# Sync engine step loop: the wait that precedes the per-step load of a weight unit

A Trainium2 kernel in raw Bass, reviewed for correctness before it was run.

## The reference

~~~python
import math
import jax, jax.numpy as jnp
from jax import lax
import numpy as np
D_MODEL = 1024
BATCH = 1
SEQ = 4096
DEPTH = 1
A_HEADS = 8
A_KV_HEADS = 2
A_HEAD_DIM = 64
A_WIDTH = A_HEADS * A_HEAD_DIM
A_KV_WIDTH = A_KV_HEADS * A_HEAD_DIM
WINDOW = 128
BLOCK = 128
ROPE_THETA = 500000.0
ROPE_DIM = A_HEAD_DIM // 4
B_HEADS = 4
B_KEY_DIM = 64
B_VAL_DIM = 128
B_KEY_WIDTH = B_HEADS * B_KEY_DIM
B_WIDTH = B_HEADS * B_VAL_DIM
B_GATE_RANK = 16
B_GATE_TEMP = 16.0
B_CHUNK = 64
NORM_EPS = 1e-6
NEG_BIG = -1e30
IN_SPLITS = (A_WIDTH, A_KV_WIDTH, A_KV_WIDTH, A_WIDTH,
             B_KEY_WIDTH, B_KEY_WIDTH, B_WIDTH, B_WIDTH, B_GATE_RANK,
             D_MODEL, D_MODEL)
D_IN = 2 * A_WIDTH + 2 * A_KV_WIDTH + 2 * B_KEY_WIDTH + 2 * B_WIDTH + B_GATE_RANK + 2 * D_MODEL
kernel_name = "hybrid_swa_sink_gla_gated_merge"
def rms_norm(x, g):
    xf = x.astype(jnp.float32)
    y = xf * lax.rsqrt(jnp.mean(xf * xf, axis=-1, keepdims=True) + NORM_EPS)
    return (y * g.astype(jnp.float32)).astype(x.dtype)
def partial_rope(t, positions):
    half = ROPE_DIM // 2
    inv_freq = jnp.exp(-math.log(ROPE_THETA) * jnp.arange(half, dtype=jnp.float32) * (2.0 / ROPE_DIM))
    ang = positions.astype(jnp.float32)[..., None] * inv_freq
    cos = jnp.cos(ang)[:, :, None, :]
    sin = jnp.sin(ang)[:, :, None, :]
    tr = t[..., :ROPE_DIM].astype(jnp.float32)
    t1, t2 = tr[..., :half], tr[..., half:]
    rot = jnp.concatenate([t1 * cos - t2 * sin, t2 * cos + t1 * sin], axis=-1)
    return jnp.concatenate([rot.astype(t.dtype), t[..., ROPE_DIM:]], axis=-1)
def sliding_window_gqa_sinks(q, k, v, sinks):
    b, s = q.shape[0], q.shape[1]
    nb = s // BLOCK
    grp = A_HEADS // A_KV_HEADS
    qb = q.reshape(b, nb, BLOCK, A_KV_HEADS, grp, A_HEAD_DIM).astype(jnp.float32)
    kb = k.reshape(b, nb, BLOCK, A_KV_HEADS, A_HEAD_DIM).astype(jnp.float32)
    vb = v.reshape(b, nb, BLOCK, A_KV_HEADS, A_HEAD_DIM).astype(jnp.float32)
    def with_prev(t):
        prev = jnp.pad(t[:, :-1], ((0, 0), (1, 0), (0, 0), (0, 0), (0, 0)))
        return jnp.concatenate([prev, t], axis=2)
    kw, vw = with_prev(kb), with_prev(vb)
    scores = jnp.einsum('bnqhgd,bnkhd->bnhgqk', qb, kw) * (A_HEAD_DIM ** -0.5)
    qi = jnp.arange(BLOCK)[:, None]
    kj = jnp.arange(2 * BLOCK)[None, :] - BLOCK
    band = (kj <= qi) & (qi - kj < WINDOW)
    blk = jnp.arange(nb)[:, None, None]
    valid = band[None] & ((blk > 0) | (kj[None] >= 0))
    scores = jnp.where(valid[None, :, None, None], scores, NEG_BIG)
    sink = sinks.astype(jnp.float32).reshape(A_KV_HEADS, grp)[None, None, :, :, None, None]
    m = jnp.maximum(jnp.max(scores, axis=-1, keepdims=True), sink)
    p = jnp.exp(scores - m)
    denom = jnp.sum(p, axis=-1, keepdims=True) + jnp.exp(sink - m)
    probs = p / denom
    out = jnp.einsum('bnhgqk,bnkhd->bnqhgd', probs, vw)
    return out.reshape(b, s, A_WIDTH).astype(q.dtype)
def gla_chunked(q, k, v, log_a):
    b, s = q.shape[0], q.shape[1]
    nc = s // B_CHUNK
    def chunks(t):
        return t.astype(jnp.float32).reshape(b, nc, B_CHUNK, B_HEADS, t.shape[-1]).transpose(0, 3, 1, 2, 4)
    qc = chunks(q) * (B_KEY_DIM ** -0.5)
    kc, vc, gc = chunks(k), chunks(v), chunks(log_a)
    cum = jnp.cumsum(gc, axis=3)
    last = cum[:, :, :, -1:, :]
    mid = cum[:, :, :, B_CHUNK // 2 - 1:B_CHUNK // 2, :]
    attn = jnp.einsum('bhnid,bhnjd->bhnij', qc * jnp.exp(cum - mid), kc * jnp.exp(mid - cum))
    causal = jnp.tril(jnp.ones((B_CHUNK, B_CHUNK), dtype=bool))
    attn = jnp.where(causal, attn, 0.0)
    o_intra = jnp.einsum('bhnij,bhnjv->bhniv', attn, vc)
    inc = jnp.einsum('bhnjd,bhnjv->nbhdv', kc * jnp.exp(last - cum), vc)
    decay = jnp.exp(last[:, :, :, 0, :]).transpose(2, 0, 1, 3)
    def step(state, xs):
        dec, add = xs
        return dec[..., None] * state + add, state
    init = jnp.zeros((b, B_HEADS, B_KEY_DIM, B_VAL_DIM), jnp.float32)
    _, s_prev = lax.scan(step, init, (decay, inc))
    o_inter = jnp.einsum('bhnid,nbhdv->bhniv', qc * jnp.exp(cum), s_prev)
    o = (o_intra + o_inter).transpose(0, 2, 3, 1, 4)
    return o.reshape(b, s, B_HEADS, B_VAL_DIM)
def hybrid_layer(x, positions, g_in, w_in, w_alpha_up, b_alpha, attn_sinks, g_gla_norm,
                 w_out_a, w_out_b, w_o):
    b, s = x.shape[0], x.shape[1]
    h = rms_norm(x, g_in)
    proj = jnp.einsum('bsd,de->bse', h, w_in)
    split_points = np.cumsum(IN_SPLITS)[:-1].tolist()
    qa, ka, va, za, qb, kb, vb, zb, a_lr, gate_a, gate_b = jnp.split(proj, split_points, axis=-1)
    qa = partial_rope(qa.reshape(b, s, A_HEADS, A_HEAD_DIM), positions)
    ka = partial_rope(ka.reshape(b, s, A_KV_HEADS, A_HEAD_DIM), positions)
    va = va.reshape(b, s, A_KV_HEADS, A_HEAD_DIM)
    oa = sliding_window_gqa_sinks(qa, ka, va, attn_sinks) * jax.nn.silu(za)
    ya = jnp.einsum('bse,ed->bsd', oa, w_out_a)
    log_a = jax.nn.log_sigmoid(
        (jnp.einsum('bsr,re->bse', a_lr, w_alpha_up) + b_alpha).astype(jnp.float32)) / B_GATE_TEMP
    ob = gla_chunked(qb.reshape(b, s, B_HEADS, B_KEY_DIM),
                     kb.reshape(b, s, B_HEADS, B_KEY_DIM),
                     vb.reshape(b, s, B_HEADS, B_VAL_DIM),
                     log_a.reshape(b, s, B_HEADS, B_KEY_DIM))
    ob = ob * lax.rsqrt(jnp.mean(ob * ob, axis=-1, keepdims=True) + NORM_EPS)
    ob = (ob.reshape(b, s, B_WIDTH) * g_gla_norm.astype(jnp.float32)).astype(x.dtype) * jax.nn.silu(zb)
    yb = jnp.einsum('bse,ed->bsd', ob, w_out_b)
    merged = jax.nn.sigmoid(gate_a) * ya + jax.nn.sigmoid(gate_b) * yb
    return x + jnp.einsum('bsd,de->bse', merged, w_o)
def setup_inputs(seed: int = 0) -> dict:
    key = jax.random.key(seed)
    ks = jax.random.split(key, 12)
    nrm = jax.random.normal
    f32 = jnp.float32
    x = nrm(ks[0], (BATCH, SEQ, D_MODEL), f32)
    positions = jnp.broadcast_to(jnp.arange(SEQ, dtype=jnp.int32)[None, :], (BATCH, SEQ))
    g_in = 1.0 + 0.02 * nrm(ks[1], (DEPTH, D_MODEL), f32)
    w_in = nrm(ks[2], (DEPTH, D_MODEL, D_IN), f32) * D_MODEL ** -0.5
    w_alpha_up = nrm(ks[3], (DEPTH, B_GATE_RANK, B_KEY_WIDTH), f32) * B_GATE_RANK ** -0.5
    b_alpha = 0.1 * nrm(ks[4], (DEPTH, B_KEY_WIDTH), f32)
    attn_sinks = 0.5 * nrm(ks[5], (DEPTH, A_HEADS), f32)
    g_gla_norm = 1.0 + 0.02 * nrm(ks[6], (DEPTH, B_WIDTH), f32)
    w_out_a = nrm(ks[7], (DEPTH, A_WIDTH, D_MODEL), f32) * A_WIDTH ** -0.5
    w_out_b = nrm(ks[8], (DEPTH, B_WIDTH, D_MODEL), f32) * B_WIDTH ** -0.5
    w_o = nrm(ks[9], (DEPTH, D_MODEL, D_MODEL), f32) * D_MODEL ** -0.5
    g_final = 1.0 + 0.02 * nrm(ks[10], (D_MODEL,), f32)
    return {"x": x, "positions": positions, "g_in": g_in, "w_in": w_in,
            "w_alpha_up": w_alpha_up, "b_alpha": b_alpha, "attn_sinks": attn_sinks,
            "g_gla_norm": g_gla_norm, "w_out_a": w_out_a, "w_out_b": w_out_b,
            "w_o": w_o, "g_final": g_final}
def reference(x, positions, g_in, w_in, w_alpha_up, b_alpha, attn_sinks, g_gla_norm,
              w_out_a, w_out_b, w_o, g_final):
    h = x
    for layer in range(DEPTH):
        h = hybrid_layer(h, positions, g_in[layer], w_in[layer], w_alpha_up[layer], b_alpha[layer],
                         attn_sinks[layer], g_gla_norm[layer], w_out_a[layer], w_out_b[layer],
                         w_o[layer])
    return rms_norm(h, g_final)
_drawn_inputs = setup_inputs
def setup_inputs(seed=0):
    import zlib
    import numpy as np
    out = dict(_drawn_inputs(seed))
    spreads = {}
    factors = {'g_in': 4.035,
     'b_alpha': 4.176,
     'attn_sinks': 64.0,
     'g_gla_norm': 24.641,
     'g_final': 8.508}
    for name, (base, spread) in spreads.items():
        noise = np.random.default_rng([zlib.crc32(name.encode()), seed]).standard_normal(out[name].shape)
        drawn = base * np.exp(spread * noise) if base else spread * noise
        out[name] = __import__('jax').numpy.asarray(drawn.astype(out[name].dtype))
    for name, factor in factors.items():
        out[name] = (out[name] * factor).astype(out[name].dtype)
    return out
~~~

## The kernel before

This version passed the check below.

Parts that the change does not touch are left out, as marked.

~~~python
from contextlib import ExitStack
import numpy as np
import concourse.bass as bass
from concourse import mybir
ALU = mybir.AluOpType
ACT = mybir.ActivationFunctionType
AX = mybir.AxisListType
F32 = mybir.dt.float32
F16 = mybir.dt.float16
I32 = mybir.dt.int32
U32 = mybir.dt.uint32
RADD = bass.bass_isa.ReduceOp.add
P = 128
D = 1024
KT = D // P
SEQ = 4096
NBLK = SEQ // P
HEADS, KVH, HD = 8, 2, 64
GRP = HEADS // KVH
HALF = HD // 8
THETA = 500000.0
BH, BK, BV = 4, 64, 128
RANK = 16
CH = 64
EPS = 1e-6
NEG = -3e38
PSCALE = 2.0 ** 14
BIG_ARG = 40.0
MAGIC = 12582912.0
ROPE_OPS = 18
QC, KC, VC, ZAC = 0, 512, 640, 768
QBC, KBC, VBC, ZBC, ALC = 1280, 1536, 1792, 2304, 2816
NA = ALC + RANK
NCONST = 5
CHUNKS = [(c, min(c + 512, NA)) for c in range(0, NA, 512)]
NCH = len(CHUNKS)
GATE_U, OUT_U, WO_U, NU = 0, 2 * KT, 2 * KT + 8, 3 * KT + 8
GA, GB, OA, OB, WO = range(5)
MAT_UNITS = {GA: (0, KT), GB: (KT, KT), OA: (OUT_U, 4), OB: (OUT_U + 4, 4), WO: (WO_U, KT)}
PIECES = ([(m, j, q) for j in range(2) for m, n in ((GA, 2), (GB, 2), (OA, 1), (OB, 1)) for q in range(n)]
          + [(WO, j, q) for j in range(2) for q in range(2)])
PK = 4
# ... lines 43 to 55 left out
def hybrid_block(nc, x, positions, g_in, w_branch, w_units, w_alpha_up, b_alpha, attn_sinks, g_gla_norm,
                 g_final, out):
    with ExitStack() as ctx:
        def sb(name, shape, dt=F32, stack=ctx):
            return stack.enter_context(nc.sbuf_tensor(name, shape, dt))
        def sem(name):
            return ctx.enter_context(nc.semaphore(name))
        bank = [ctx.enter_context(nc.psum_tensor(f"bank{i}", [P, 512], F32)) for i in range(8)]
        hts = nc.dram_tensor("hts", [NBLK, P, 2 * KT * P], F16, kind="Internal").ap()
        ots = nc.dram_tensor("ots", [NBLK, P, 2 * D], F16, kind="Internal").ap()
# ... lines 66 to 88 left out
        GH, WA, OPER = 2 * KT * 2 * D, 2 * BH * D, 2 * KT * P
# ... lines 90 to 92 left out
        ob0 = weights[:, GH + WA + OPER:GH + WA + 2 * OPER].rearrange("p (a k t) -> p a k t", a=2, k=KT)
        s_usq = sem("unit_squares")
        s_pj = sem("projected")
        s_us = sem("unit_sums")
# ... lines 97 to 185 left out
        ACT_K, DVE_K = (0, 1), (2, 3)
        NP_ = len(PIECES)
        NPRE = 5
        def unit_scales(dve):
            dve.wait_ge(s_usq, NU)
            dve.tensor_reduce(usum[:, GA:GB + 1], usq[:, 0:OUT_U].rearrange("p (m k) -> p m k", k=KT),
                              AX.X, ALU.add).then_inc(s_us, 1)
# ... lines 193 to 207 left out
        with ExitStack() as actx:
# ... lines 209 to 288 left out
            tick = sa("tick", [P, 2])
            ang = proj[1][:, 0:256]
            turns = [proj[1][:, 256 * i:256 * (i + 1)] for i in range(1, 4)]
            pos_i = proj[1][:, 1024:1024 + NBLK].bitcast(I32)
            pos_f = proj[1][:, 1056:1056 + NBLK]
            wsq = sa("wsq", [P, NCH, KT])
            wsum = sa("wsum", [P, NCH])
            wall = sa("wall", [P, NCH])
            wpow = sa("wpow", [P, NCH])
            winv = sa("winv", [P, NCH])
            wgi = sa("wgi", [P, NCH, KT])
            s_raw = [[sem(f"raw_{e}_{half}") for half in ("first", "last")] for e in ("even", "odd")]
            s_wsq = sem("w_squares")
            s_wsum = sem("w_square_sum")
            s_wall = sem("w_sum_over_rows")
            s_wsm = sem("w_scales")
            s_whi = [sem("w_hi_by_scalar"), sem("w_hi_by_vector")]
            s_wps = sem("w_scaled_by_pool")
            s_wlo = [sem("w_lo_by_vector"), sem("w_lo_by_pool")]
            s_ub = sem("unit_loaded")
            s_x = [sem("x_even"), sem("x_odd")]
            s_xss = sem("x_square_sum")
            s_xv = sem("x_var")
            s_xt = sem("x_rsqrt_table")
            s_xn = sem("x_rsqrt_newton")
            s_x16 = sem("x_split")
            s_hT = sem("x_transposed")
            s_hst = [sem("hT_stored_even"), sem("hT_stored_odd")]
            s_evA = sem("evac_by_scalar")
            s_evD = sem("evac_by_vector")
            s_vh = sem("v_hi")
            s_vb = sem("v_lo")
            s_rm = sem("rope_products")
            s_rp = sem("roped")
            s_t1 = sem("qk_transposed")
            s_qk = sem("qk_scales")
            s_qT = sem("q_hi")
            s_kh = sem("k_hi")
            s_ql = sem("q_lo")
            s_kT = sem("aT_copied_k_lo")
            s_gT = sem("gT_copied")
            s_z = sem("forget_logits")
            s_zs = sem("forget_logits_copied")
            s_spm = sem("softplus_clamped")
            s_spt = sem("softplus_table")
            s_sp = sem("softplus")
            s_cum = sem("gate_sums")
            s_car = sem("gate_carry")
            s_dif = sem("gate_differences")
            s_e = sem("gate_exps")
            s_gq = sem("gla_factors")
            s_sc = sem("scores")
            s_pv0 = sem("previous_scores_copied")
            s_sel = sem("scores_selected")
            s_mx = sem("row_maxima")
            s_sm = sem("softmax_shift")
            s_es = sem("sink_exps")
            s_ex = sem("score_exps")
            s_den = sem("denominators")
            s_pt = sem("probs_transposed")
            s_pth = sem("probs_hi")
            s_ptl = sem("probs_lo")
            s_ptm = sem("probs_masked")
            s_at = sem("gla_scores")
            s_am = sem("gla_scores_masked")
            s_pvo = sem("attention_out")
            s_kt = sem("gla_keys_turned")
            s_k2 = sem("gla_keys_copied")
            s_go = sem("gla_out")
            s_inc = sem("state_increment")
            s_st = sem("state_updated")
            s_og = sem("gla_out_copied")
            s_gss = sem("gla_square_sum")
            s_gv = sem("gla_var")
            s_gt = sem("gla_rsqrt_table")
            s_gn = sem("gla_rsqrt_newton")
            s_slm = sem("silu_clamped")
            s_slt = sem("silu_tables")
            s_sll = sem("silu_softplus")
            s_sle = sem("silu_sigmoid")
            s_sl = sem("silu")
            s_br = sem("branches_normed")
            s_gat = sem("branches_gated")
            s_om = sem("out_maxima")
            s_o16 = sem("out_split")
            s_ost = sem("out_stored")
            s_rope = sem("rotary_angles")
            s_trig = sem("rotary_tables")
            s_zero = sem("cleared")
            stage = [arena[:, i, :] for i in range(2)]
            def raw(n):
                a, b = CHUNKS[n]
                return stage[n % 2][:, 0:KT * (b - a)].rearrange("p (k n) -> p k n", k=KT)
            def load_chunk(sp, n):
                a, b = CHUNKS[n]
                for s in s_wlo:
                    need(sp, s, n - 1)
                for half in range(2):
                    k = slice(half * KT // 2, (half + 1) * KT // 2)
                    sp.dma_start(raw(n)[:, k], w_branch[half * D // 2:(half + 1) * D // 2, a:b]
                                 .rearrange("(k p) n -> p k n", p=P)).then_inc(s_raw[n % 2][half], 16)
            def chunk_squares(act, n):
                a, b = CHUNKS[n]
                for k in range(KT):
                    if k % (KT // 2) == 0:
                        act.wait_ge(s_raw[n % 2][2 * k // KT], 16 * (n // 2 + 1))
                    last = act.activation(wh[:, k, a:b], raw(n)[:, k, :], ACT.Square, scale=gain[:, k:k + 1],
                                          accum_out=wsq[:, n, k:k + 1])
                last.then_inc(s_wsq, 1)
            def chunk_sum(dve, n):
                dve.wait_ge(s_wsq, n + 1)
                dve.tensor_reduce(wsum[:, n:n + 1], wsq[:, n, :], AX.X, ALU.add).then_inc(s_wsum, 1)
            def chunk_over_rows(pool, n):
                pool.wait_ge(s_wsum, n + 1)
                pool.partition_all_reduce(wall[:, n:n + 1], wsum[:, n:n + 1], P, RADD).then_inc(s_wall, 1)
            def chunk_scale(dve, n):
                c = slice(n, n + 1)
                dve.wait_ge(s_wall, n + 1)
                power_of_two(dve, wall[:, c], wpow[:, c], wscale[:, c], winv[:, c], s_wsm, 5 * n)
                dve.wait_ge(s_wsm, 5 * n + 4)
                dve.tensor_scalar(wgi[:, n, :], gain[:, 0:KT], winv[:, c], None, ALU.mult).then_inc(s_wsm, 1)
            ACT_HI = range(0, 3)
            DVE_HI = range(3, KT)
            DVE_LO = range(0, 7)
            POOL_LO = range(7, KT)
            def chunk_hi(eng, n, ks):
                a, b = CHUNKS[n]
                eng.wait_ge(s_wsm, 5 * n + 5)
                for k in ks:
                    if ks is ACT_HI:
                        last = eng.activation(wh[:, k, a:b], raw(n)[:, k, :], ACT.Copy, scale=wgi[:, n, k:k + 1])
                    else:
                        last = eng.tensor_scalar(wh[:, k, a:b], raw(n)[:, k, :], wgi[:, n, k:k + 1], None,
                                                 ALU.mult)
                last.then_inc(s_whi[0 if ks is ACT_HI else 1], 1)
            def chunk_lo(dve, n):
                a, b = CHUNKS[n]
                dve.wait_ge(s_whi[0], n + 1)
                dve.wait_ge(s_whi[1], n + 1)
                for k in DVE_LO:
                    last = dve.scalar_tensor_tensor(wl[:, k, a:b], raw(n)[:, k, :], wgi[:, n, k:k + 1],
                                                    wh[:, k, a:b], ALU.mult, ALU.subtract)
                last.then_inc(s_wlo[0], 1)
            def chunk_lo_pool(pool, n):
                a, b = CHUNKS[n]
                pool.wait_ge(s_whi[1], n + 1)
                for k in POOL_LO:
                    last = pool.tensor_scalar(raw(n)[:, k, :], raw(n)[:, k, :], wgi[:, n, k:k + 1], None,
                                              ALU.mult)
                last.then_inc(s_wps, 1)
                pool.wait_ge(s_wps, n + 1)
                k = slice(POOL_LO[0], KT)
                pool.tensor_tensor(wl[:, k, a:b], raw(n)[:, k, :], wh[:, k, a:b],
                                   ALU.subtract).then_inc(s_wlo[1], 1)
            def steps(eng, step):
                for t in range(4):
                    step(t, t // 2, t % 2)
                with eng.Fori(0, (NBLK - 6) // 2) as i:
                    for u in range(2):
                        step(i * 2 + (4 + u), i + 2, u)
                for t in range(NBLK - 2, NBLK + 2):
                    step(t, t // 2, t % 2)
            def known(t):
                return isinstance(t, int)
            def has_front(t):
                return not known(t) or t < NBLK
            def has_xprep(t):
                return not known(t) or t + 1 < NBLK
            def has_back(t):
                return not known(t) or 1 <= t <= NBLK
            def has_turn(t):
                return not known(t) or 2 <= t <= NBLK + 1
            block = actx.enter_context(nc.Block())
            @block.sync
            def _(sp):
                def turn_x(n, h, u):
                    sp.dma_start(hT[u].rearrange("p a k t -> p (a k) t"), x16.rearrange("p a n -> p (a n)"),
                                 transpose=True).then_inc(s_hT, 16)
                def load_x(n, h, u):
                    sp.dma_start(xin[u][:, :], x[bass.ds(n * P, P), :]).then_inc(s_x[u], 16)
                load_x(0, 0, 0)
                sp.dma_start(gain[:, 0:KT], g_in).then_inc(s_gin, 16)
                load_chunk(sp, 0)
                sp.dma_start(pos_i, positions).then_inc(s_pos, 16)
                load_chunk(sp, 1)
                sp.dma_start(gain[:, KT:2 * KT], g_in).then_inc(s_const, 16)
                sp.dma_start(gain[:, OUT_U + 4:WO_U], g_gla_norm).then_inc(s_const, 16)
                sp.dma_start(wal[:, :], w_alpha_up).then_inc(s_const, 16)
                sp.dma_start(bal[:, :], b_alpha).then_inc(s_const, 16)
                sp.dma_start(sinks[:, :], attn_sinks.partition_broadcast(P)).then_inc(s_const, 16)
                load_x(1, 0, 1)
                sp.wait_ge(s_x16, 2)
                turn_x(0, 0, 0)
                load_chunk(sp, 2)
                sp.wait_ge(s_hT, 16)
                sp.dma_start(hts[0], hT[0][:, :, :, :].rearrange("p a k t -> p (a k t)")).then_inc(s_hst[0], 16)
                for n in range(3, NCH):
                    load_chunk(sp, n)
                def step(t, h, u):
                    if has_front(t):
                        if known(t):
                            need(sp, s_usq, t)
                        sp.dma_start(unit[:, :], w_units[bass.ds(t, 1)].rearrange("a p n -> (a p) n")
                                     ).then_inc(s_ub, 16)
                    if has_turn(t):
                        need(sp, s_o16, (t - 1) * 4)
                        sp.dma_start(ots[bass.ds(t - 2, 1)].rearrange("a p n -> (a p) n"),
                                     o16[:, :, :].rearrange("p a n -> p (a n)")).then_inc(s_ost, 16)
                    if has_xprep(t):
                        need(sp, s_x16, (t + 2) * 2)
                        if not known(t) or t + 2 < NBLK:
                            load_x(t + 2, h + 1, u)
                        turn_x(t + 1, h + u, 1 - u)
                        need(sp, s_hT, (t + 2) * 16)
                        sp.dma_start(hts[bass.ds(t + 1, 1)].rearrange("a p n -> (a p) n"),
                                     hT[1 - u][:, :, :, :].rearrange("p a k t -> p (a k t)")
                                     ).then_inc(s_hst[1 - u], 16)
                    if known(t) and t == NBLK:
                        sp.wait_ge(s_x16, NBLK * 2)
                        load_piece(sp, 0)
                        sp.wait_ge(s_hT, 16 * NBLK)
                        sp.wait_ge(s_pj, (NBLK - 1) * NCH)
                        sp.wait_ge(s_hst[0], 16 * (NBLK // 2))
                        load_piece(sp, 1)
                        sp.wait_ge(s_usq, NU)
                        sp.wait_ge(s_pj, NBLK * NCH)
                        sp.wait_ge(s_hst[1], 16 * (NBLK // 2))
                        load_piece(sp, 2)
                        sp.wait_ge(s_ost, 16)
                        sp.dma_start(hb0.rearrange("p a k t -> p (a k t)"), hts[0]).then_inc(s_hb[0], 16)
                        sp.dma_start(ob0.rearrange("p a k t -> p (a k) t"), ots[0], transpose=True
                                     ).then_inc(s_ob[0], 16)
                        load_piece(sp, 3)
                        load_piece(sp, 4)
                steps(sp, step)
                for i in range(5, NPRE + 3):
                    load_piece(sp, i)
                for s, n in ((s_hst[0], NBLK // 2), (s_hst[1], NBLK // 2), (s_ost, NBLK)):
                    sp.wait_ge(s, 16 * n)
            @block.gpsimd
            def _(pool):
                pool.memset(ident[:, :], 0.0).then_inc(s_id, 1)
                pool.memset(ident16[:, :], 0.0).then_inc(s_id, 1)
                pool.memset(tri[:, :], 1.0).then_inc(s_id, 1)
                pool.memset(triT[:, :], 1.0).then_inc(s_id, 1)
                pool.memset(triT16[:, :], 1.0).then_inc(s_id, 1)
                pool.memset(triN16[:, :], 1.0).then_inc(s_id, 1)
                pool.wait_ge(s_id, 6)
                for m in (ident, ident16):
                    pool.affine_select(out=m[:, :], in_=m[:, :], compare_op=ALU.not_equal, fill=1.0, base=0,
                                       pattern=[[-1, P]], channel_multiplier=1).then_inc(s_msk, 1)
                for m, op, sign in ((tri, ALU.is_ge, 1), (triT, ALU.is_ge, -1), (triT16, ALU.is_ge, -1),
                                    (triN16, ALU.is_gt, 1)):
                    pool.affine_select(out=m[:, :], in_=m[:, :], compare_op=op, fill=0.0, base=0,
                                       pattern=[[-sign, P]], channel_multiplier=sign).then_inc(s_msk, 1)
                pool.memset(gain[:, OUT_U:OUT_U + 4], 1.0).then_inc(s_gain, 1)
                pool.memset(gain[:, WO_U:NU], 1.0).then_inc(s_gain, 1)
                pool.memset(q1[:, :, :, :], 0.0).then_inc(s_zero, 1)
                pool.memset(q5[:, :, :, :], 0.0).then_inc(s_zero, 1)
                pool.memset(state[:, :, :, :], 0.0).then_inc(s_zero, 1)
                pool.memset(att[:, :, :], 0.0).then_inc(s_zero, 1)
                pool.memset(carry[:, :, :], 0.0).then_inc(s_zero, 1)
                pool.memset(seg[:, :, :], 1.0).then_inc(s_zero, 1)
                pool.wait_ge(s_zero, 6)
                pool.memset(seg[:, :, 0:1], 0.0).then_inc(s_zero, 1)
                for n in range(NCH):
                    chunk_over_rows(pool, n)
                    chunk_lo_pool(pool, n)
                def step(t, h, u):
                    if not has_back(t):
                        return
                    b, pr = t - 1, proj[1 - u]
                    pool.wait_ge(s_evA, t * 3)
                    pool.wait_ge(s_evD, t * 3)
                    pool.wait_ge(s_trig, 2)
                    qk = pr[:, 0:VC].rearrange("p (h d) -> p h d", d=HD)
                    x1, x2 = qk[:, :, 0:HALF], qk[:, :, HALF:2 * HALF]
                    c = cosT[:, bass.ds(b, 1), :].broadcast_to([P, HEADS + KVH, HALF])
                    s = sinT[:, bass.ds(b, 1), :].broadcast_to([P, HEADS + KVH, HALF])
                    for n, (a, f) in enumerate(((x1, c), (x2, s), (x2, c), (x1, s))):
                        pool.tensor_tensor(rt[:, n], a, f, ALU.mult).then_inc(s_rm, 1)
                    need(pool, s_rm, t * 4)
                    pool.tensor_tensor(x1, rt[:, 0], rt[:, 1], ALU.subtract).then_inc(s_rp, 1)
                    pool.tensor_tensor(x2, rt[:, 2], rt[:, 3], ALU.add).then_inc(s_rp, 1)
                    if known(t) and t == NBLK:
                        pool.wait_ge(s_us, 3)
                        pool.partition_all_reduce(uall[:, :], usum[:, :], P, RADD).then_inc(s_ua, 1)
                        for i in range(2):
                            split_piece_pool(pool, i)
                    need(pool, s_sle, t)
                    pool.tensor_tensor(sil[:, 0:512], sil[:, 0:512], pr[:, ZAC:ZAC + 512], ALU.mult).then_inc(s_sl, 1)
                    pool.tensor_tensor(sil[:, 512:], sil[:, 512:], pr[:, ZBC:ZBC + 512], ALU.mult).then_inc(s_sl, 1)
                    if known(t) and t == NBLK:
                        for i in range(2, NPRE):
                            split_piece_pool(pool, i)
                steps(pool, step)
            @block.scalar
            def _(act):
                def x_squares(n, h, u):
                    need(act, s_x[u], 16 * h + 16)
                    act.activation(junk[:, :], xin[u][:, :], ACT.Square, accum_out=ss[:, :]).then_inc(s_xss, 1)
                def x_table(n):
                    rsqrt_table(act, s_xv, n + 1, s_xt, n * 2, var[:, :], lnv[:, :], y0[:, :])
                def evac(t, u, c):
                    a, b = CHUNKS[c]
                    act.wait_ge(s_pj, t * NCH + (c + 1))
                    if c == 0:
                        need(act, s_inc, t - 1)
                        need(act, s_gat, t - 1)
                        src = bank[0][:, :].rearrange("p (g j d) -> p g j d", g=KVH, j=GRP)
                        dst = proj[u][:, 0:512].rearrange("p (j g d) -> p g j d", g=KVH, j=GRP)
                        for g in range(KVH):
                            last = act.activation(dst[:, g], src[:, g], ACT.Copy, scale=wscale[:, 0:1])
                    else:
                        last = act.activation(proj[u][:, a:b], bank[0][:, 0:b - a], ACT.Copy,
                                              scale=wscale[:, c:c + 1])
                    last.then_inc(s_evA, 1)
                act.preload_act_table_set("natural_log_exp_and_others")
                x_squares(0, 0, 0)
                x_table(0)
                act.wait_ge(s_gin, 16)
                for n in range(NCH):
                    chunk_squares(act, n)
                    if n in (2, 4):
                        evac(0, 0, n - 2)
                    chunk_hi(act, n, ACT_HI)
                act.wait_ge(s_rope, 2 + 2 * ROPE_OPS + 3)
                act.activation(sinT[:, :, :].rearrange("p n i -> p (n i)"), ang, ACT.Sin).then_inc(s_trig, 1)
                act.activation(cosT[:, :, :].rearrange("p n i -> p (n i)"), turns[0],
                               ACT.Sin).then_inc(s_trig, 1)
                act.preload_act_table_set("natural_log_exp_and_others")
                def step(t, h, u):
                    b, pr = t - 1, proj[1 - u]
                    back = has_back(t)
                    if has_xprep(t):
                        x_squares(t + 1, h + u, 1 - u)
                    if has_front(t) and not (known(t) and t == 0):
                        evac(t, u, 0)
                    if back:
                        if known(t) and b == 0:
                            act.wait_ge(s_qk, 4)
                        need(act, s_t1, b * 3 + 1)
                        for g in range(KVH):
                            rows = slice(g * HD, (g + 1) * HD)
                            act.activation(qs[rows, g].rearrange("p j t -> p (j t)"), bank[4][rows, :],
                                           ACT.Copy, scale=qkin[rows, 0:1]).then_inc(s_qT, 1)
                        need(act, s_t1, b * 3 + 2)
                        for g in range(KVH):
                            rows = slice(g * HD, (g + 1) * HD)
                            for half in range(2):
                                last = act.activation(ks[1 - u][half * HD:(half + 1) * HD, g], bank[5][rows, 0:P],
                                                      ACT.Copy, scale=qkin[rows, 1:2])
                        last.then_inc(s_kh, 1)
                        need(act, s_t1, b * 3 + 3)
                        act.activation(gT[:, :, :].rearrange("p j t -> p (j t)"), bank[6][:, :],
                                       ACT.Copy).then_inc(s_gT, 1)
                        need(act, s_pvo, b)
                        act.activation(vbuf[1 - u][:, 0], pr[:, VC:VC + P], ACT.Copy, scale=qkin[:, 1:2]
                                       ).then_inc(s_vh, 1)
                    if has_xprep(t):
                        x_table(t + 1)
                    if has_front(t):
                        if known(t) and t == 0:
                            act.wait_ge(s_gain, 2)
                            act.wait_ge(s_const, 16 * NCONST)
                        need(act, s_ub, (t + 1) * 16)
                        act.activation(unit[:, :], unit[:, :], ACT.Square, scale=gain[:, bass.ds(t, 1)],
                                       accum_out=usq[:, bass.ds(t, 1)]).then_inc(s_usq, 1)
                    if back:
                        need(act, s_slm, b * 2 + 2)
                        act.activation(sil, sil, ACT.Exp).then_inc(s_slt, 1)
                        need(act, s_slt, b * 2 + 1)
                        act.activation(sil, sil, ACT.Ln, bias=1.0).then_inc(s_slt, 1)
                        if known(t) and t == NBLK:
                            split_piece(act, 0, ACT_K, ())
                        if not (known(t) and b == 0):
                            for g in range(KVH):
                                need(act, s_sc, b * 4 + (2, 4)[g])
                                act.activation(scs[:, g * GRP:(g + 1) * GRP, :].rearrange("p h k -> p (h k)"),
                                               bank[(5, 7)[g]][:, :], ACT.Copy).then_inc(s_pv0, 1)
                        need(act, s_spm, b + 1)
                        act.activation(sp_, sp_, ACT.Exp).then_inc(s_spt, 1)
                        need(act, s_spt, b * 2 + 1)
                        act.activation(sp_, sp_, ACT.Ln, bias=1.0).then_inc(s_spt, 1)
                        need(act, s_sm, b * 3 + 3)
                        act.activation(es[:, :], dsk[:, :], ACT.Exp).then_inc(s_es, 1)
                        for hd in range(HEADS):
                            act.activation(scs[:, hd, :], scs[:, hd, :], ACT.Exp, bias=nm[:, hd:hd + 1],
                                           scale=ssc[:, 0:1], accum_out=rsum[:, hd:hd + 1]).then_inc(s_ex, 1)
                    if has_front(t) and not (known(t) and t == 0):
                        evac(t, u, 2)
                    if back:
                        for g in range(KVH):
                            need(act, s_pt, b * 2 + 1 + g)
                            act.activation(ptc[:, 0, g * GRP:(g + 1) * GRP].rearrange("p h k -> p (h k)"),
                                           bank[(4, 6)[g]][:, :], ACT.Copy, scale=PSCALE).then_inc(s_pth, 1)
                        need(act, s_dif, b * 4 + 4)
                        need(act, s_gq, b * 8)
                        need(act, s_st, b * 4)
                        for o, i, sc in ((e1, d1, 1), (e2, d1, -1), (e3, d3, 1), (e4, d4, -1),
                                         (e5k, d5, -1)):
                            act.activation(o, i, ACT.Exp, scale=sc / 16.0).then_inc(s_e, 1)
# ... lines 691 to 1485 left out
_INS = ["x", "positions", "g_in", "w_branch", "w_units", "w_alpha_up", "b_alpha", "attn_sinks",
        "g_gla_norm", "g_final"]
def kernel(**inputs):
# ... lines 1489 to 1501 left out
    for name in _INS:
        a = _np.ascontiguousarray(laid[name])
        arrays[f"in_{name}_dram"] = a
        args.append(nc.dram_tensor(f"in_{name}_dram", a.shape, _mybir.dt.from_np(a.dtype),
                                   kind="ExternalInput").ap())
    out = nc.dram_tensor("out_0_dram", (SEQ, D), _mybir.dt.float32, kind="ExternalOutput").ap()
# ... lines 1508 to 1511 left out
~~~

## The change

Each step of the sync engine loads one weight unit, which the scalar engine then squares in place to get its scale. The change makes every step, static or in the hardware loop, wait before that load for the previous hT store of the parity about to be reused. That store must finish before `turn_x` refills the same hT half. The wait on the unit squares, which existed only in the unrolled steps, is dropped in favour of this one uniform wait.

~~~diff
--- before.py
+++ after.py
@@ -485,10 +485,9 @@
                 for n in range(3, NCH):
                     load_chunk(sp, n)
                 def step(t, h, u):
                     if has_front(t):
-                        if known(t):
-                            need(sp, s_usq, t)
+                        need(sp, s_hst[1 - u], 16 * (h + u))
                         sp.dma_start(unit[:, :], w_units[bass.ds(t, 1)].rearrange("a p n -> (a p) n")
                                      ).then_inc(s_ub, 16)
                     if has_turn(t):
                         need(sp, s_o16, (t - 1) * 4)
~~~

## The check

The check is the build for the chip, then a run in the instruction-level simulator with its race detector on. The run must end, and the outputs must be finite and agree with the reference within bounds. The ways it can end:

A. it passes
B. a data race: two accesses to the same memory (SBUF, PSUM or DRAM) that nothing orders, a PSUM bank conflict among them
C. a semaphore race: a wait that different increments can meet, or an increment or clear that is not ordered with a wait and can change what the wait sees
D. deadlock or hang: instructions wait on each other for ever, whether the build finds the cycle, the simulator stops, or the run times out
E. NaN or inf turns up in an output or on the way
F. wrong values: finite, but they differ from the reference by more than the check allows
G. a read of memory that was never written or still holds another tile's data, or an access out of bounds
H. the build refuses the kernel: no space, an operand or instruction that the hardware rules do not allow, or a check of the builder such as low-precision accumulation
I. the chip stops the program with an error

## The review, before the run

**New wait, counts.** `turn_x(t + 1, ...)` fills `hT[1 - u]`, and its store increments `s_hst[1 - u]`.
- Before step t issues that store, blocks of parity 1-u up to t-1 have been stored.
- For u=0, t=2h, these are blocks 1, 3, ..., 2h-1, so h stores and 16h.
- For u=1, t=2h+1, these are blocks 0, 2, ..., 2h, so h+1 stores and 16(h+1).
- Both equal `16 * (h + u)`. At t=0 the target is 0. At t=31 it is 256, met by block 30's store from step 29.
- SP issued each awaited store at step t-2 or in the preamble, so the wait cannot hang.
- The next increment of that semaphore comes from SP after the wait, so no later increment can meet it.

**hT.** The wait strengthens the order between the store that reads `hT[1 - u]` and the transpose that overwrites it. This part is sound.

**unit, the doubtful buffer.** SP's DMA writes it. ACT reads and overwrites it in `act.activation(unit[:, :], unit[:, :], ACT.Square, ...)`, which increments `s_usq`. Load t must follow square t-1, which is `s_usq >= t`. The removed lines said so for t = 1, 2, 3, 30, 31. The new wait concerns an hT store and carries no news of ACT's square.

**What else could order load t after square t-1.** In step t-1, after load t-1, SP waits only for:
- `s_o16` at (t-2)*4, which concerns older output blocks;
- `s_x16` at (t+1)*2;
- `s_hT` at (t+1)*16.

The `s_x16` wait proves that ACT ran `x_table(t)`. In ACT's step t-1 that call stands before the unit square. It covers the square only if the engine that splits x, apparently VectorE, first waits on something ACT does after the square.

In the loop such a chain must exist, because the old code had no `s_usq` wait there and passed. Likely links are the softplus, `s_ex` or evacuation of chunk 2. All of these follow the square in ACT order once `back` is true and t is not 0. Steps 2, 3, 30 and 31 probably inherit the chain.

**Step 0 to step 1.**
- In step 0 `has_back(0)` is false, so no softplus, score exponential or silu follows the square.
- `evac(0, 0, 0)` and `evac(0, 0, 2)` were already run in the preamble, before the square.
- ACT's step 0 is therefore `x_squares(1)`, `x_table(1)`, the gain and constant waits, `s_ub >= 16`, then square 0.
- Only something after that, such as the evacuation of chunk 4, could carry the news.
- SP meanwhile waits `s_x16 >= 4` and `s_hT >= 32`. In step 1 it waits `s_hst[0] >= 16`, the store of block 0 from the preamble. Then it issues load 1 into `unit`.
- No visible line puts square 0 before that load. The old `need(sp, s_usq, 1)` did. That the old guard was kept exactly for static steps suggests it was needed there.

**Semaphore side effect.** With load 1 unordered, its 16 increments of `s_ub` are also unordered with ACT's `s_ub >= 16`. The Trainium skill's DMA page warns that two DMAs in flight on one semaphore can satisfy a wait together. The write to `unit` is the more direct conflict.

**Safe.**
- `s_usq` still reaches NU = 32 for `unit_scales` and for SP's wait at t == NBLK.
- Shapes, dtypes and DMA patterns are unchanged.
- `need` already takes register expressions of this form (`16 * h + 16`), so the build should accept it.
- Simulated timing would probably still give right values, since load 1 comes after a transpose and its wait.

**Least trust.** The load of `w_units[1]` in static step 1 deserves the least. The remaining doubt is the hidden position of the x split in VectorE's step 0.

Chances: A 25, B 55, C 11, D 2, E 1, F 3, G 1, H 1, I 1.

Forecast: B

## The result

The version failed with a data race.

~~~text
RaceCondition: Single-core race (core 0)
WRITE(tiles) without proper synchronization with prior op WRITE(tiles) which is Activation instruction #78, but this WRITE is only synchronized with Activation instructions through #77. The current op is SDMA packets on HWDGE queue of SP (qSPDynamicHW) engines 0,1,2,3,4,5,6,7,8,9,10,11,12,13,14,15 (#27 on engine 0).
Prior Instruction I-600 : ACT Activation wait:S[unit_loaded]>=16 out=[dt.float32@tiles_set+5120:[[6144, 128], [1, 1024]], dt.float32@usq_set:[[32, 128], [1, 1]]] in=[dt.float32@tiles_set+5120:[[6144, 128], [1, 1024]], 0, dt.float32@gain_set:[[32, 128], [1, 1]], 0] func=ActivationFunctionType.Square  update:S[unit_squares]++1
Current Instruction I-92 :  SP DMACopy wait:S[hT_stored_even]>=16 out=[dt.float32@tiles_set+5120:[[6144, 128], [1, 1024]]] in=[dt.float32@in_w_units_dram_set+131072:[[1024, 128], [1, 1024]]] queue=qSPDynamicHW mode=Copy oob_is_err=True cce_op=AluOpType.bypass single_packet=False ant_dge_precooked=True  update:S[unit_loaded]+=16
~~~

## The repair

A later version passed the same check. Against the failing version:

~~~diff
--- before.py
+++ after.py
@@ -480,18 +480,20 @@
                 sp.wait_ge(s_x16, 2)
                 turn_x(0, 0, 0)
                 load_chunk(sp, 2)
                 sp.wait_ge(s_hT, 16)
                 sp.dma_start(hts[0], hT[0][:, :, :, :].rearrange("p a k t -> p (a k t)")).then_inc(s_hst[0], 16)
                 for n in range(3, NCH):
                     load_chunk(sp, n)
                 def step(t, h, u):
                     if has_front(t):
+                        if known(t):
+                            need(sp, s_usq, t)
                         need(sp, s_hst[1 - u], 16 * (h + u))
                         sp.dma_start(unit[:, :], w_units[bass.ds(t, 1)].rearrange("a p n -> (a p) n")
                                      ).then_inc(s_ub, 16)
                     if has_turn(t):
                         need(sp, s_o16, (t - 1) * 4)
                         sp.dma_start(ots[bass.ds(t - 2, 1)].rearrange("a p n -> (a p) n"),
                                      o16[:, :, :].rearrange("p a n -> p (a n)")).then_inc(s_ost, 16)
                     if has_xprep(t):
                         need(sp, s_x16, (t + 2) * 2)
~~~

## Why

**The fault.** The change removed `if known(t):` with `need(sp, s_usq, t)` from the head of the sync engine's step. It put `need(sp, s_hst[1 - u], 16 * (h + u))` there instead. The load that follows writes `unit`. The scalar engine reads and overwrites that same buffer in `act.activation(unit[:, :], unit[:, :], ACT.Square, ...)`, and in the printed lines only that instruction increments `s_usq`. The new wait concerns a store of hT, so it says nothing about the square.

**Which trip.** Each unit is 128 × 1024 elements. The source offset `in_w_units_dram_set+131072` is therefore `w_units[1]`, the load of static step t = 1. There h = 0 and u = 1, so the new wait is `s_hst[0] >= 16`, printed as `S[hT_stored_even]>=16`. The prior instruction waits `S[unit_loaded]>=16`, which is `(t + 1) * 16` at t = 0, so it is square 0. Both accesses are at `tiles_set+5120`. The report says WRITE against WRITE because the square runs in place.

**Order of events.**
1. In step 0 SP issues load 0. It then waits `s_x16 >= 4`, issues `turn_x(1, ...)`, waits `s_hT >= 32` and stores block 1.
2. ACT in step 0 runs `x_squares(1, ...)` and `x_table(1)`. It then waits on `s_gain`, `s_const` and `s_ub` and runs square 0. `has_back(0)` is false, so none of the `if back:` work follows.
3. In step 1 SP waits `s_hst[0] >= 16`. That store was issued in SP's own preamble, right after `sp.wait_ge(s_hT, 16)`, so it carries no news from ACT's step 0.
4. SP issues load 1 into `unit`.

What SP knows of ACT's step 0 comes through `s_x16`. The x split, whose lines are left out, should need the rsqrt table, which ACT computes before square 0. The tool says SP is ordered behind ACT instructions through #77 and that the square is #78. This fits a chain that ends at `x_table(1)`. The split and the body of `rsqrt_table` are left out, so the naming of #77 is an inference.

**The repair.** It restores `if known(t):` and `need(sp, s_usq, t)` ahead of the load. At t = 1 this is `s_usq >= 1`, met only when square 0 has completed. At t = 2, 3, 30 and 31 it likewise covers squares up to t-1. This is a cure: it adds the missing order between the last use of `unit` and its refill. It also puts load 1's increments of `s_ub` after ACT's `s_ub >= 16` has passed.

The line `need(sp, s_hst[1 - u], 16 * (h + u))` stays in the passing version. It did not cause the race and does not cure it. The fault was the removal, not the addition.

**What is not settled.** The loop trips have no `s_usq` wait in any of the three versions, and the first and last pass. Some other chain must order them, but the lines that form it are not all printed. The checker stopped at step 1, so nothing shows whether steps 2, 3, 30 and 31 need the guard too. A guard for t = 1 alone is not run. The version before passed without the hT wait, so that wait was not needed for this check.

## On a chip

It could do harm on a chip: the engines and DMA queues run unsynchronised, so load 1 could land while square 0 still reads or writes `unit`, spoiling the sum of unit 0 or the data of unit 1. This rests on the code and on the Trainium skill's architecture page, which calls unsynced concurrent access to one memory a real hazard. Load 1 also comes after a transpose and its wait, so the window may be rare; no chip run is shown, and the effect of a wrong sum on the output is not settled.

## The review in hindsight

The forecast was right, and so was the place: "the load of `w_units[1]` in static step 1". Two steps decided it. The first was to ask what the new wait proves, and to answer that it "carries no news of ACT's square". The second was to follow the only remaining path, `s_x16`, and see that `x_table(t)` stands before the unit square in ACT's step. Checking step 0 separately then showed that `has_back(0)` is false, so the later ACT work that may order other steps is absent. The tool's "only synchronized with Activation instructions through #77", against a square at #78, agrees.

One argument was weaker than the rest. "That the old guard was kept exactly for static steps suggests it was needed there" infers need from presence. The run bears it out for step 1 only; for steps 2, 3, 30 and 31 the question stays open. The remark that the simulated values would probably still be right was not run either.

## What to carry to other kernels

When one wait replaces another ahead of a buffer refill, name the last readers and writers of that buffer and ask whether the new wait can pass before each of them has completed. Here a correctly counted wait on a neighbouring buffer did not order this refill behind the square. Trace the first unrolled steps separately from the loop, because work that is skipped there can be the very link that orders later trips. A wait on an engine's earlier output covers that engine at most up to the instruction that produced it.
